# A change to a kernel

A Trainium2 kernel in raw Bass. Each change is traced through the code before it is run; then its result is given, and at the end why.

## The inputs

From the reference program:

~~~python
D_MODEL = 1024
BATCH = 1
SEQ = 256
DEPTH = 2
N_A = DEPTH // 2
N_B = DEPTH - N_A
LRU_WIDTH = D_MODEL
LRU_HEADS = 8
LRU_BLOCK = LRU_WIDTH // LRU_HEADS
LRU_CONV = 4
LRU_C = 8.0
N_HEADS = 8
HEAD_DIM = D_MODEL // N_HEADS
Q_BLOCK = 128
D_FF = 3 * D_MODEL
FFN_CONV = 3
DN_ALPHA = (2 * DEPTH) ** 0.25
DN_BETA = (8 * DEPTH) ** -0.25
LN_EPS = 1e-5
GRID_W = 64
CTX_LEN = 256
A_GROUPS = 4
A_GROUP_DIM = 128
A_WIDTH = A_GROUPS * A_GROUP_DIM
B_WIDTH = 512
CONV_WIDTH = 31
CONV_PAD = (CONV_WIDTH - 1) // 2
AB_IN = A_WIDTH + 2 * B_WIDTH
AB_MIX = A_WIDTH + B_WIDTH
C_HEADS = 4
C_KV_HEADS = 2
C_GROUP = C_HEADS // C_KV_HEADS
C_HEAD_DIM = 128
C_WIDTH = C_HEADS * C_HEAD_DIM
C_KV_WIDTH = C_KV_HEADS * C_HEAD_DIM
D_HEADS = 4
D_NOPE = 128
D_ROPE = 64
D_V = 128
Q_LORA = 384
KV_LORA = 256
D_WIDTH = D_HEADS * D_V
CD_IN = C_WIDTH + 2 * C_KV_WIDTH + Q_LORA + KV_LORA + D_ROPE
CD_MIX = C_WIDTH + D_WIDTH
ROPE_THETA = 10000.0
N_GROUPS = 4
EXPERTS_PER_GROUP = 8
TOP_K = 2
def setup_inputs(seed=0):
    out = dict(first_inputs(seed))
    for name, value in second_inputs(seed + 1).items():
        if name != "x":
            out[name + "_2"] = value
    return out
def setup_inputs(seed=0):
    import zlib
    import numpy as np
    out = dict(_drawn_inputs(seed))
    spreads = {}
    factors = {'lru_b_in': 3.617,
     'lru_conv_b': 4.266,
     'lru_b_gates': 8.0,
     'lru_b_out': 6.014,
     'ffn_conv_b': 6.565,
     'ctx_2': 3.014,
     'norm_mix_g_2': 3.889,
     'conv_b_2': 7.22,
     'conv_norm_g_2': 5.1,
     'q_norm_g_2': 8.0,
     'k_norm_g_2': 8.0,
     'cq_norm_g_2': 8.0,
     'ckv_norm_g_2': 8.0,
     'router_grp_b_2': 8.0,
     'router_exp_b_2': 5.64}
    for name, (base, spread) in spreads.items():
        noise = np.random.default_rng([zlib.crc32(name.encode()), seed]).standard_normal(out[name].shape)
        drawn = base * np.exp(spread * noise) if base else spread * noise
        out[name] = __import__('jax').numpy.asarray(drawn.astype(out[name].dtype))
    for name, factor in factors.items():
        out[name] = (out[name] * factor).astype(out[name].dtype)
    return out
~~~

## The kernel

This version passes the check below. Parts that the changes do not touch are left out, as marked.

~~~python
from contextlib import ExitStack
import numpy as np
import concourse.bass as bass
from concourse import mybir
ALU = mybir.AluOpType
ACT = mybir.ActivationFunctionType
AX = mybir.AxisListType
F32 = mybir.dt.float32
BF16 = mybir.dt.bfloat16
I32 = mybir.dt.int32
ds = bass.ds
P = 128
D = 1024
KT = D // P
S = 256
N2 = 2 * S
NH = 8
FF = 3 * D
CH = 512
NJ = FF // CH
MJ = CH // P
SLOTS = 6
MSLOTS = 6
ALPHA = (2 * 2) ** 0.25
LN_EPS = 1e-5
RMS_EPS = 1e-6
NE = 32
B = 64
NTOK = [2 * S, S]
NBLK = [2 * (((2 * n + NE * B) // B + 1) // 2) for n in NTOK]
CONV = 31
PADC = CONV // 2
GRID_W = 64
LN_MEAN, LN_STD, LN_VAR = 0, 2, 3
VEC = {}
_at = 0
for _name, _cols in [
    ("lru_b_in", 16), ("lru_conv_w", 4 * 8), ("lru_conv_b", 8), ("lru_b_gates", 16), ("lru_a", 8),
    ("lru_b_out", 8), ("ffn_conv_w", 2 * 3 * 48), ("ffn_conv_b", 2 * 48), ("ln_g", 4 * 8),
    ("ln_b", 4 * 8), ("c", 16), ("mod_b", 2 * 48), ("norm_mix_g", 16), ("norm_ffn_g", 16),
    ("conv_w", CONV * 4), ("conv_b", 4), ("conv_norm_g", 4), ("q_g", 1), ("k_g", 1), ("cq_g", 3),
    ("ckv_g", 2), ("final_g", 8),
]:
    VEC[_name] = _at
    _at += _cols
NVEC = _at
TAB = {}
_at = 0
for _name, _cols in [
    ("ident", 128), ("suffix", 128), ("before", 128), ("ones", 128), ("swap", 128), ("dft_d", 256),
    ("cos_l", 512), ("sin_l", 512), ("cos_c", 256), ("sin_c", 256), ("cos_d", 256), ("sin_d", 256),
    ("mask", 512), ("iota", 128), ("thresh", 8),
]:
    TAB[_name] = _at
    _at += _cols
NTAB = _at
def tables():
    t = np.zeros((P, NTAB), np.float32)
    p = np.arange(P)
    put = lambda name, a: t.__setitem__((slice(0, a.shape[0]), slice(TAB[name], TAB[name] + a.shape[1])), a)
    put("ident", np.eye(P))
    put("suffix", (p[:, None] >= p[None, :]).astype(np.float64))
    put("before", (p[:, None] < p[None, :]).astype(np.float64))
    put("ones", np.ones((P, P)))
    put("swap", (p[:, None] == (p[None, :] ^ 1)).astype(np.float64))
    ang = 2 * np.pi * np.outer(p, p) / P
    put("dft_d", np.concatenate([np.cos(ang), np.sin(ang)], 1) / np.sqrt(S * P))
    l = np.arange(S)
    ang = 2 * np.pi * (np.outer(l, l) % S) / S
    both = lambda a: a.reshape(2, P, S).transpose(1, 0, 2).reshape(P, 2 * S)
    put("cos_l", both(np.cos(ang)))
    put("sin_l", both(-np.sin(ang)))
    row, col = (l // GRID_W).astype(np.float32), (l % GRID_W).astype(np.float32)
    for name, dim in (("c", 128), ("d", 64)):
        nf = dim // 4
        inv = (np.float32(10000.0) ** (-np.arange(nf, dtype=np.float32) / np.float32(nf))).astype(np.float32)
        a = np.concatenate([inv[:, None] * row[None], inv[:, None] * col[None]], 0).astype(np.float64)
        cos, sin = np.repeat(np.cos(a), 2, 0), np.repeat(np.sin(a), 2, 0)
        sin[0::2] *= -1
        put("cos_" + name, cos)
        put("sin_" + name, sin)
    k = np.arange(S).reshape(2, P).T
    put("mask", (k[:, :, None] < l[None, None, :]).astype(np.float64).reshape(P, 2 * S))
    put("iota", np.tile(p, (P, 1)).astype(np.float64))
    put("thresh", np.tile(np.arange(8) * B, (P, 1)).astype(np.float64))
    return t
class Chain:
    def __init__(self, eng, sem):
        self.eng, self.sem, self.n, self.turn, self.per, self.start = eng, sem, 0, None, 0, 0
    def mark(self, ins):
        self.n += 1
        ins.then_inc(self.sem, 1)
        return self.n
    def wait(self, n):
        if self.turn is None:
            self.eng.wait_ge(self.sem, n)
        else:
            self.eng.wait_ge(self.sem, self.turn * self.per + n)
    def __call__(self, ins):
        self.wait(self.mark(ins))
    def loop(self, turn, per):
        self.turn, self.per, self.start = turn, per, self.n
    def end_loop(self, turns=None):
        assert self.n - self.start == self.per, (self.n - self.start, self.per)
        self.turn = None
        if turns is not None:
            self.n = self.start + self.per * turns
def build(nc, a):
    ctx = ExitStack()
    with ctx:
        def sb(name, shape, dt=F32):
            return ctx.enter_context(nc.sbuf_tensor(name, shape, dt))
        def sem(name):
            return ctx.enter_context(nc.semaphore(name))
        def sems(name, n):
            return [sem(f"{name}{i}") for i in range(n)]
        ring = sb("ring", [P, MSLOTS, KT * CH])
        X = sb("X", [P, KT, N2])
        H = sb("H", [P, KT, N2])
        S1 = sb("S1", [P, KT, N2])
        S2 = sb("S2", [P, KT, N2])
        S3 = sb("S3", [P, KT, N2])
        vec = sb("vec", [P, NVEC])
        tab = sb("tab", [P, NTAB])
        std = sb("std", [P, 2, N2])
        modv = sb("modv", [P, 2, 48, 2])
        gsv = sb("gsv", [P, 4, KT, 2])
        cs = sb("cs", [P, 16])
        sp = sb("sp", [P, 8, 8])
        rw = sb("rw", [P, 2, KT, 36])
        rb = sb("rb", [1, 2, 36])
        zb = sb("zb", [P, CH], BF16)
        rt = sb("rt", [P, 1024])
        dst = sb("dst", [P, 4, 2], I32)
        plan = sb("plan", [1, 2, 64], I32)
        T = ctx.enter_context(nc.psum_tensor("T", [P, 8, 512], F32))
        def tabv(name, n, off=0, rows=P):
            return tab[0:rows, TAB[name] + off:TAB[name] + off + n]
        def vc(name, i=0, n=1):
            return vec[:, VEC[name] + i:VEC[name] + i + n]
        ident, ones = tabv("ident", P), tabv("ones", P)
        def flat(t):
            return t[:, :, :].rearrange("p a n -> p (a n)")
        def part(t, off, *dims):
            n = int(np.prod(dims))
            v = flat(t)[:, off:off + n]
            if len(dims) == 2:
                return v.rearrange("p (a b) -> p a b", a=dims[0])
            if len(dims) == 3:
                return v.rearrange("p (a b c) -> p a b c", a=dims[0], b=dims[1])
            return v
        x1 = X[:, :, 0:S]
        y_rows = nc.dram_tensor("y_rows", (max(NBLK) * B, D), F32, kind="Internal").ap()
        def cols(w, n0, n):
            return w[:, n0:n0 + n].rearrange("(k p) n -> p k n", p=P)
        chunks, c0 = [], {}
        slot_of, nth, prev, _users = [], [], [], {}
        def add(name, sources, slots):
            c0[name] = len(chunks)
            for src, s_ in zip(sources, slots, strict=True):
                c = len(chunks)
                chunks.append(src)
                slot_of.append(s_)
                users = _users.setdefault(s_, [])
                prev.append(users[-1] if users else None)
                users.append(c)
                nth.append(len(users))
        def ffn_slots(a0, a1):
            return [x for j in range(NJ) for x in ((a0, a1)[j % 2], (a0, a1)[j % 2] + 1, 4, 4, 5)]
# ... lines 170 to 184 left out
        def slot(c, k=KT, n=CH):
            return ring[:, slot_of[c], 0:k * n].rearrange("p (k n) -> p k n", k=k)
        def mslot(s, k=KT, n=CH):
            return ring[:, s, 0:k * n].rearrange("p (k n) -> p k n", k=k)
# ... lines 189 to 199 left out
        def bank(u, n=2 * S):
            return T[:, u % 4, 0:n]
        def pair(u):
            return T[:, u % 4, :].rearrange("p (a n) -> p a n", a=2)
        def take(pe, u):
            if u >= 4:
                pe.wait_ge(free[u % 4], u // 4)
        def got(eng, u):
            eng.wait_ge(full[u % 4], u // 4 + 1)
        def read(eng, u):
            eng.wait_ge(free[u % 4], u // 4 + 1)
# ... lines 211 to 223 left out
        def pipelined(n, base):
            order = [("a", 0), ("a", 1)]
            for i in range(n):
                order.append(("b", i))
                if i >= 1:
                    order.append(("c", i - 1))
                if i + 2 < n:
                    order.append(("a", i + 2))
            order.append(("c", n - 1))
            return order, {key: base + j for j, key in enumerate(order)}
# ... lines 234 to 238 left out
        ln_src, ln_mean, ln_xc, ln_sq, ln_var = sem("ln_src"), sem("ln_mean"), sem("ln_xc"), sem("ln_sq"), sem("ln_var")
        ln_std, ln_nrm, x_ready = sem("ln_std"), sem("ln_nrm"), sem("x_ready")
        f_full, f_id, f_conv, f_gelu = sem("f_full"), sem("f_id"), sem("f_conv"), sem("f_gelu")
        g_ready, g_used = sem("g_ready"), sem("g_used")
        mod_acc_ready, mod_sum, mod_out = sem("mod_acc_ready"), sem("mod_sum"), sem("mod_out")
        mod_row, mod_turned = sem("mod_row"), sem("mod_turned")
        at_ln, at_l, at_e, at_w0, at_w = sem("at_ln"), sem("at_l"), sem("at_e"), sem("at_w0"), sem("at_w")
        gs_ready = sem("gs_ready")
        n_sq, n_ms, n_std, n_nrm, h_ready = sem("n_sq"), sem("n_ms"), sem("n_std"), sem("n_nrm"), sem("h_ready")
        ln_rs, ln_bc, n_rs, n_bc = sem("ln_rs"), sem("ln_bc"), sem("n_rs"), sem("n_bc")
        yc_ready, yn_ready, yb_ready = sem("yc_ready"), sem("yn_ready"), sem("yb_ready")
        act_own, dve_own = sem("act_own"), sem("dve_own")
        s_out = sem("s_out")
        r = {k: sem(k) for k in (
            "ge", "gx", "m_ready", "dest", "planned", "zeroed", "m_full", "sg", "hm", "hT_full", "hT", "xT", "tr",
            "y_full", "m_act", "oh", "oh_own", "y_all", "cb")}
        for k, n in (("landed", MSLOTS), ("y_st", 2), ("cg", 4)):
            r[k] = sems(k, n)
        cd_sq, cd_qk, cd_n, cd_rot = sem("cd_sq"), sem("cd_qk"), sem("cd_n"), sem("cd_rot")
        so_m, so_n = sem("so_m"), sem("so_n")
        block = ctx.enter_context(nc.Block())
        N_CONST, N_LATE = 2, 5
        att_order, att_u = pipelined(NH, u0["att"])
        so_order, so_u = pipelined(16, u0["soft"])
        def first_turn(eng, l):
            return 1 + eng.value_load(plan[0:1, 0, 0:1], min_val=NE // 2 - 1, max_val=NBLK[0] // 2 - 1) if l else 0
        def final_turn(eng, l, t0):
            return t0 + eng.value_load(plan[0:1, l, 0:1], min_val=NE // 2 - 1, max_val=NBLK[l] // 2 - 1)
        def turn_of_layer(i, t0, l):
            return i if l == 0 else nc.s_assert_within(i - t0, 0, NBLK[l] // 2 - 1, skip_runtime_bounds_check_because=
                                                       "the loop runs from t0 over at most that many turns")
        ybr, xp, xbr, gi, gr, av = (part(S1, 0, 8, S), part(S1, 2048, 8, S), part(S2, 0, 8, S),
                                    part(S2, 2048, 8, S), part(S3, 0, 8, S), part(S3, 2048, 8, S))
# ... lines 272 to 278 left out
        U = part(S2, 0, 4, 2, S + 2 * PADC)
# ... lines 280 to 282 left out
        yb = part(S3, 1024, 2, 512)
# ... lines 284 to 291 left out
        def kt8(t, k, n=S):
            return t[:, k, 0:n]
        TT = [NTOK[l] // P for l in range(2)]
        nsq0 = [0, 4, 6, 10, 14, 18]
        ACT_F = ACT.Identity
        @block.sync
        def _(sp_):
# ... lines 299 to 312 left out
            def static(c):
                if prev[c] is not None:
                    released(prev[c])
                src = chunks[c]
                k, n = src.shape[1], src.shape[2]
                sp_.dma_start(slot(c, k, n), src).then_inc(w_landed[slot_of[c]], 16)
            def ffn(l):
# ... lines 320 to 323 left out
                down = down.rearrange("(f p) n -> p f n", p=P)
                def load(i, p, j, peeled=False):
                    src = (up[:, :, ds(i * (2 * CH) + p * CH, CH)], up[:, :, ds(i * (2 * CH) + (p * CH + FF), CH)],
                           mw[:, :, ds(i * (4 * CH) + 2 * p * CH, CH)], mw[:, :, ds(i * (4 * CH) + (2 * p + 1) * CH, CH)],
                           down[:, ds(i * (2 * MJ) + p * MJ, MJ), :])[j]
                    c = base + 5 * p + j
                    if peeled:
                        released(prev[c])
                    else:
                        released(prev[c + 10], i - 1)
                    sp_.dma_start(slot(c, src.shape[1], src.shape[2]), src).then_inc(w_landed[slot_of[c]], 16)
                def pair_of_turns(i, peeled=False):
                    load(i, 0, 0, peeled)
                    if not peeled:
                        load(i - 1, 1, 3)
                    for p, j in ((0, 1), (0, 2), (0, 4), (1, 0), (0, 3), (1, 1), (1, 2), (1, 4)):
                        load(i, p, j, peeled)
# ... lines 341 to 344 left out
            def moe(l):
                weights = (a["exp_w_gate"], a["exp_w_up"], a["exp_w_down"])
                def load(m, w):
                    if m % 3 == 2:
                        src, dst_ = w.rearrange("e (c p a) n -> p (e c) (a n)", c=2, p=P), mslot(m, 2, 2 * D)
                    else:
                        src, dst_ = w.rearrange("e (p k) n -> p (e k n)", p=P), ring[:, m, :]
                    sp_.dma_start(dst_, src).then_inc(r["landed"][m], 16)
                for m in (3, 4, 5, 2, 0, 1):
                    released(max(c for c in _users[m] if c < before_moe[l]))
                    load(m, weights[m % 3][l][m // 3:m // 3 + 1])
                sp_.wait_ge(r["planned"], l + 1)
                t0 = first_turn(sp_, l)
                tl = final_turn(sp_, l, t0)
                def expert_of(i, s):
                    at = turn_of_layer(i, t0, l)
                    return sp_.value_load(plan[0:1, l, ds(at * 2 + (1 + s), 1)], min_val=0, max_val=NE - 1)
                def gate_up(i, s, e):
                    sp_.wait_ge(r["m_full"], 2 * i + (s + 1))
                    for j in range(2):
                        load(3 * s + j, weights[j][l][ds(e, 1)])
                def down(i, s, e):
                    sp_.wait_ge(r["y_full"], 2 * i + (s + 1))
                    load(3 * s + 2, weights[2][l][ds(e, 1)])
                gate_up(t0 + 1, 0, expert_of(t0 + 1, 0))
                with sp_.Fori(t0 + 1, tl) as i:
                    a0, b0 = expert_of(i, 0), expert_of(i, 1)
                    gate_up(i, 1, b0)
                    down(i, 0, a0)
                    gate_up(i + 1, 0, expert_of(i + 1, 0))
                    down(i, 1, b0)
                a0, b0 = expert_of(tl, 0), expert_of(tl, 1)
                gate_up(tl, 1, b0)
                down(tl, 0, a0)
                down(tl, 1, b0)
                if l == 0:
                    sp_.wait_ge(r["y_full"], tl * 2 + 4)
                    for t in range(TT[0]):
                        sp_.wait_ge(r["cg"][t], 32)
            for c in range(0, c0["ffn0"]):
                static(c)
# ... lines 386 to 396 left out
        def _(pe):
            def landed(c):
                pe.wait_ge(w_landed[slot_of[c]], 16 * nth[c])
            def dense(c, n_tiles, rhs, u, width, k_tiles=KT, n=CH, m0=0, ready=None):
# ... lines 401 to 413 left out
            def quarter_sums(x, n, start, stop, bank_=7):
                for q in range(4):
                    ins = pe.matmul(T[32 * q:32 * q + 32, bank_, 0:n // 4], ones[:, 0:32], x[:, q * n // 4:(q + 1) * n // 4],
                                    start=start, stop=stop)
                return ins
            def spread(n, bank_=6):
                for q in range(4):
                    ins = pe.matmul(T[:, bank_, q * n // 4:(q + 1) * n // 4], ident[:, 32 * q:32 * q + 1].to_broadcast([P, P]),
                                    std[:, 1, 0:n // 4], start=True, stop=True)
                return ins
            def keep_busy(n, bank_=5):
                for _ in range(n):
                    pe.matmul(T[:, bank_, :], zb[:, 0:P], zb[:, :], start=True, stop=True)
# ... lines 427 to 451 left out
            def ffn(l):
                base = c0[f"ffn{l}"]
                with pe.Fori(0, NJ // 2) as i:
                    for p in range(2):
                        ca, cb, cd = (base + 5 * p + j for j in (0, 1, 4))
                        wa, wb, wd = slot(ca), slot(cb), slot(cd, MJ, D)
                        def up(m):
                            pe.wait_ge(f_conv, i * 8 + (4 * p + 24 * l + m + 1))
                            for h, w in ((0, wa), (1, wb)):
                                for k in range(KT):
                                    if p == 0 and m == 0 and h == 0:
                                        pe.wait_ge(x_ready, 16 * l + k + 1)
                                    ins = pe.matmul(T[:, m % 2, h * S:(h + 1) * S], w[:, k, m * P:(m + 1) * P],
                                                    x1[:, k, :], start=(k == 0), stop=(k == KT - 1))
                            ins.then_inc(f_full, 1)
                        def down(m):
                            pe.wait_ge(g_ready, i * 8 + (4 * p + 24 * l + m + 3))
                            for d in range(KT):
                                ins = pe.matmul(T[:, 4 + d // 2, (d % 2) * S:(d % 2 + 1) * S], wd[:, m, d * P:(d + 1) * P],
                                                gT[:, m % 2, :], start=False, stop=False, skip_group_check=True)
                            ins.then_inc(g_used, 1)
                        pe.wait_ge(w_landed[slot_of[ca]], i * 16 + 16 * nth[ca])
                        pe.wait_ge(w_landed[slot_of[cb]], i * 16 + 16 * nth[cb])
                        up(0)
                        up(1)
# ... lines 477 to 493 left out
            def norm_sums(r, k_tiles=KT, n=N2, sq=S1, off=0):
                for k in range(k_tiles):
                    if k % 2 == 0:
                        pe.wait_ge(n_sq, nsq0[r] + k // 2 + 1)
                    ins = quarter_sums(sq[:, off + k, 0:n], n, k == 0, k == k_tiles - 1)
                ins.then_inc(n_ms, 1)
            def norm_spread(r, n=N2):
                pe.wait_ge(n_rs, r + 1)
                spread(n).then_inc(n_bc, 1)
            def norm(r, k_tiles=KT, n=N2, sq=S1, off=0):
                norm_sums(r, k_tiles, n, sq, off)
                keep_busy(6)
                norm_spread(r, n)
                keep_busy(6)
# ... lines 508 to 545 left out
            def experts(l):
# ... lines 547 to 549 left out
                    pe.sem_inc(r["y_full"], 2)
                def turn_tokens(i):
                    pe.wait_ge(r["xT"], 2 * i + 1)
                    pe.wait_ge(r["oh"], i + 1)
                    for k in range(KT):
                        for t in range(TT[l]):
                            ins = pe.matmul(T[:, 6 + k // 4, (k % 4) * P:(k % 4 + 1) * P],
                                            hrow[:, t, k * P:(k + 1) * P], onehot[:, t, :],
                                            start=(t == 0), stop=(t == TT[l] - 1))
                    ins.then_inc(r["tr"], 1)
                def up(i, s):
                    pe.wait_ge(r["landed"][3 * s], 16 * i + 16)
                    pe.wait_ge(r["landed"][3 * s + 1], 16 * i + 16)
                    pe.wait_ge(r["xT"], 2 * i + (s + 2))
                    for k in range(KT):
                        for c in range(2):
                            ins = pe.matmul(T[c * B:(c + 1) * B, s, :].rearrange("p (g n) -> p g n", g=2),
                                            xgT[:, k, s * B:(s + 1) * B],
                                            ring[:, 3 * s:3 * s + 2, k * CH + c * 256:k * CH + (c + 1) * 256],
                                            start=(k == 0), stop=(k == KT - 1))
                    ins.then_inc(r["m_full"], 1)
                def turn_hidden(i, s):
                    pe.wait_ge(r["hm"], 2 * i + (s + 1))
                    for j in range(2):
                        ins = pe.transpose(T[:, 2, j * P:(j + 1) * P], hm[:, s, j * P:(j + 1) * P], ident)
                    ins.then_inc(r["hT_full"], 1)
                def down(i, s):
                    pe.wait_ge(r["landed"][3 * s + 2], 16 * i + 16)
                    pe.wait_ge(r["m_act"], 2 * i + (s + 1))
                    pe.wait_ge(r["hT"], 2 * i + (s + 1))
                    wd = mslot(3 * s + 2, MJ, D)
                    for f in range(MJ):
                        off = (f % 2) * P + (f // 2) * B
                        for n in range(2):
                            ins = pe.matmul(T[n * B:(n + 1) * B, 4 + s, :], hT[:, s, off:off + B],
                                            wd[:, f, n * 512:(n + 1) * 512], start=(f == 0), stop=(f == MJ - 1))
                    ins.then_inc(r["y_full"], 1)
                for j in range(1, 5):
                    if 2 * TT[l] >= j:
# ... lines 589 to 608 left out
            def combine(l):
                tt = TT[l]
                pe.wait_ge(r["cb"], 4 + 2 * l)
                per = 4 // tt
                for k in range(KT):
# ... lines 614 to 733 left out
            def out_ab(m, tiles):
                for k in tiles:
                    if k >= 4:
                        pe.wait_ge(yb_ready, k - 3)
                    rhs = S1[:, k, :] if k < 4 else S3[:, k - 4, :]
                    ins = pe.matmul(bank(u + m), slot(c + m // 4)[:, k, (m % 4) * P:(m % 4 + 1) * P], rhs,
                                    start=(k == 0), stop=(k == KT - 1))
                return ins
# ... lines 742 to 836 left out
            for j in range(3):
                take(pe, u + j)
                rhs = qk[:, j, :] if j < 2 else qk[:, 2:4, 0:S]
                out = bank(u + j) if j < 2 else pair(u + j)
                pe.matmul(out, tabv("swap", P), rhs, start=True, stop=True).then_inc(full[(u + j) % 4], 1)
            u = u0["rope_d"]
            read(pe, u0["uq"] + 3)
            for j in range(3):
                take(pe, u + j)
                rhs = part(S2, 2560 + 512 * j, 512)[0:64, :] if j < 2 else kr[0:64, 0:S]
                pe.matmul(bank(u + j, 512 if j < 2 else S)[0:64, :], tabv("swap", 64, rows=64), rhs,
                          start=True, stop=True).then_inc(full[(u + j) % 4], 1)
            keep_busy(28)
            pe.wait_ge(cd_rot, 2)
# ... lines 851 to 885 left out
        def _(act):
            own = Chain(act, act_own)
            A = nc.scalar.activation
            def layer_norm(i):
                for j in range(4):
                    act.wait_ge(ln_xc, 4 * i + j + 1)
                    A(lsq[:, 2 * j:2 * j + 2, :], lxc[:, 2 * j:2 * j + 2, :], ACT.Square).then_inc(ln_sq, 1)
                act.wait_ge(ln_var, i + 1)
                A(std[:, 0, 0:S // 4], T[:, LN_VAR, 0:S // 4], ACT.Sqrt, scale=1.0 / D, bias=LN_EPS).then_inc(ln_std, 1)
                for k in range(KT):
                    act.wait_ge(ln_nrm, 8 * i + k + 1)
                    A(x1[:, k, :], lns[:, k, :], ACT_F, bias=vc("ln_b", 8 * i + k)).then_inc(x_ready, 1)
            def ffn(l):
                with act.Fori(0, NJ // 2) as i:
                    for t, m in ((t, t % 4) for t in range(8)):
                        for h in range(2):
# ... lines 902 to 906 left out
                            A(hab[:, m % 2, h, :], T[:, m % 2, h * S:(h + 1) * S], ACT_F,
                              scale=vec[:, ds(i * 8 + (VEC["ffn_conv_w"] + cw), 1)],
                              bias=vec[:, ds(i * 8 + (VEC["ffn_conv_b"] + cb), 1)]).then_inc(f_id, 1)
                        act.wait_ge(f_conv, i * 8 + (24 * l + t + 3))
                        A(hab[:, m % 2, 0, :], hab[:, m % 2, 0, :], ACT.Gelu_apprx_tanh).then_inc(f_gelu, 1)
                        if m == 3:
                            act.wait_ge(mod_sum, i * 2 + (t // 4 + NJ * l + 1))
                            A(mrow, T[:, 2, :], ACT.Copy).then_inc(mod_row, 1)
            def norm(r, src, k_tiles=KT, n=N2, sq=S1, off=0, wait=None, shift=None):
                for j in range(k_tiles // 2):
                    if wait is not None:
                        wait(2 * j + 1)
                    A(sq[:, off + 2 * j:off + 2 * j + 2, 0:n], src[:, 2 * j:2 * j + 2, 0:n],
# ... lines 920 to 931 left out
            def evac(u, out, n=512, rows=P, in_=None, scale=1.0, func=ACT_F, bias=0.0):
                got(act, u)
                A(out, bank(u, n)[0:rows, :] if in_ is None else in_, func, scale=scale, bias=bias)\
                    .then_inc(free[u % 4], 1)
            def route(l):
                tt = TT[l]
                u = u0[f"lgT{l}"]
                evac(u, lgT[:, 0:tt * P], in_=bank(u, tt * P)[0:36, :])
                nc.scalar.preload_act_table(ACT.Exp)
                for j in range(2 * tt):
                    u = u0[f"rows{l}"] + j
                    evac(u, hrow[:, j // 2, :].rearrange("p (k q) -> p k q", k=KT)[:, :, (j % 2) * 64:(j % 2 + 1) * 64],
                         in_=bank(u).rearrange("p (q k) -> p k q", k=KT))
                act.wait_ge(r["ge"], l + 1)
                A(rt[:, 512:512 + 5 * tt], rt[:, 512:512 + 5 * tt], ACT.Exp).then_inc(r["gx"], 1)
            def experts(l):
                nc.scalar.preload_act_table(ACT.Silu)
                act.wait_ge(r["planned"], l + 1)
                t0 = first_turn(act, l)
                tl = final_turn(act, l, t0)
                if l == 0:
                    for s in range(2):
                        act.sem_inc(r["y_st"][s], 32)
                    act.sem_inc(r["m_act"], 2)
                act.wait_ge(r["zeroed"], 16 * 4)
                def gate(i, s):
                    act.wait_ge(r["m_full"], 2 * i + (s + 3))
                    A(sg[:, s, :], T[:, s, 0:256], ACT.Silu).then_inc(r["sg"], 1)
                def store(i, s):
                    at = turn_of_layer(i, t0, l)
                    act.wait_ge(r["y_st"][s], 32 * i + 32)
                    act.wait_ge(r["y_full"], 2 * i + (s + 3))
                    A(yb[:, s, :], T[:, 4 + s, :], ACT.Copy).then_inc(r["m_act"], 1)
                    act.wait_ge(r["m_act"], 2 * i + (s + 3))
                    for n in range(2):
                        act.dma_start(y_rows[ds(at * (2 * B) + s * B, B), n * 512:(n + 1) * 512],
                                      yb[n * B:(n + 1) * B, s, :]).then_inc(r["y_st"][s], 16)
                gate(t0, 0)
                with act.Fori(t0, tl) as i:
                    gate(i, 1)
                    store(i, 0)
                    gate(i + 1, 0)
                    store(i, 1)
                gate(tl, 1)
                store(tl, 0)
                store(tl, 1)
                for s in range(2):
                    act.wait_ge(r["y_st"][s], tl * 32 + 64)
                act.sem_inc(r["y_all"], 1)
            act.dma_start(x1, a["xT"].rearrange("(k p) n -> p k n", p=P)).then_inc(s_const, 16)
            act.dma_start(vec[:, :], a["vec"]).then_inc(s_const, 16)
            act.wait_ge(s_const, 16 * N_CONST)
            act.dma_start(tab[:, :], a["tab"]).then_inc(s_tab, 16)
            act.wait_ge(s_sp, 1)
            A(sp[:, 1, :], sp[:, 0, :], ACT.Exp, scale=-1.0).then_inc(s_sp, 1)
            act.wait_ge(s_const, 16 * N_CONST)
            A(cs[:, :], vc("c", 0, 16), ACT.Sigmoid).then_inc(s_cs, 1)
            for i in range(4):
                u = u0["lru_x"] + i
                got(act, u)
                for j in range(2):
                    m = 2 * i + j
                    ins = A(xp[:, m, :], pair(u)[:, j, :], ACT_F, bias=vc("lru_b_in", 8 + m))
                ins.then_inc(free[u % 4], 1)
            def gelu_branch(i, u):
                got(act, u)
                for j in range(2):
                    m = 2 * i + j
                    ins = A(ybr[:, m, :], pair(u)[:, j, :], ACT.Gelu_apprx_tanh, bias=vc("lru_b_in", m))
                ins.then_inc(free[u % 4], 1)
# ... lines 1002 to 1101 left out
            for n in range(16 + 2):
                if n < 16:
# ... lines 1104 to 1109 left out
                    A(pp[:, n % 2, :], bank(so_u["a", n]), ACT.Exp, scale=scale, bias=rt[:, 2 * n:2 * n + 1],
                      accum_out=rt[:, 64 + 2 * n:65 + 2 * n]).then_inc(free[so_u["a", n] % 4], 1)
                if n >= 2:
                    h, t = (n - 2) // 2, n % 2
# ... lines 1114 to 1119 left out
        def _(dve):
            own = Chain(dve, dve_own)
            V = nc.vector
            STT = V.scalar_tensor_tensor
            def layer_norm(i):
                dve.wait_ge(ln_mean, i + 1)
                for j in range(4):
                    STT(out=lxc[:, 2 * j:2 * j + 2, :], in0=T[:, LN_MEAN:LN_MEAN + 1, 0:S].to_broadcast([P, 2, S]), scalar=-1.0 / D,
                        in1=lns[:, 2 * j:2 * j + 2, :], op0=ALU.mult, op1=ALU.add).then_inc(ln_xc, 1)
                dve.wait_ge(ln_std, i + 1)
                V.reciprocal(std[:, 1, 0:S // 4], std[:, 0, 0:S // 4]).then_inc(ln_rs, 1)
                dve.wait_ge(ln_bc, i + 1)
                dve.wait_ge(ln_xc, 4 * i + 4)
                for k in range(KT):
                    STT(out=lns[:, k, :], in0=lxc[:, k, :], scalar=vc("ln_g", 8 * i + k), in1=T[:, LN_STD, 0:S],
                        op0=ALU.mult, op1=ALU.mult).then_inc(ln_nrm, 1)
            def residual(units, i):
                for j, u in enumerate(units):
                    got(dve, u)
                    for h in range(2):
                        k = 2 * j + h
                        ins = STT(out=lns[:, k, :], in0=x1[:, k, :], scalar=ALPHA, in1=pair(u)[:, h, :],
                                  op0=ALU.mult, op1=ALU.add)
                    ins.then_inc(free[u % 4], 1)
            def ffn(l):
# ... lines 1145 to 1150 left out
                with dve.Fori(0, NJ // 2) as i:
                    own.loop(i, 2 * (4 * 3 + 30))
                    def mod_steps(p, first, n):
                        for q in range(first, first + n):
                            j, k, v = q // 16, (q // 2) % 8, q % 2
# ... lines 1156 to 1173 left out
                        def tap(h, w, shift):
                            cw = 3 * 48 * l + w * 48 + 24 * h + t
                            return STT(out=hab[:, b, h, shift:S], in0=T[:, b, h * S:(h + 1) * S - shift],
                                       scalar=vec[:, ds(i * 8 + (VEC["ffn_conv_w"] + cw), 1)],
                                       in1=hab[:, b, h, shift:S], op0=ALU.mult, op1=ALU.add)
# ... lines 1179 to 1207 left out
            def norm(r, gain, n=N2, out=H, q=None):
                dve.wait_ge(n_std, r + 1)
                V.reciprocal(std[:, 1, 0:n // 4], std[:, 0, 0:n // 4]).then_inc(n_rs, 1)
                dve.wait_ge(n_bc, r + 1)
                for k in range(KT):
                    for v in range(n // S):
                        ins = STT(out=out[:, k, v * S:(v + 1) * S], in0=X[:, k, v * S:(v + 1) * S],
                                  scalar=gain(k, v), in1=T[:, 6, v * S:(v + 1) * S], op0=ALU.mult, op1=ALU.mult)
                    ins.then_inc(n_nrm, 1)
            def add_gated(u, k, l, which, width, half_=None):
                for v in range(width // S):
                    src = bank(u)[:, v * S:(v + 1) * S] if half_ is None else pair(u)[:, half_, :]
                    ins = STT(out=X[:, k, v * S:(v + 1) * S], in0=src, scalar=modv[:, l, which * 8 + k, v:v + 1],
                              in1=X[:, k, v * S:(v + 1) * S], op0=ALU.mult, op1=ALU.add)
                return ins
            rel = rt[:, 720:728]
            def rows(l, turn, n):
                step = 4 // TT[l]
                for t in range(TT[l]):
                    oh = onehot[:, t, :]
                    V.tensor_scalar(oh, tabv("iota", P), rel[:, t:t + 1], None, ALU.is_equal)\
                        .then_inc(r["oh_own"], step)
                    dve.wait_ge(r["oh_own"], (0 if turn is None else turn * 5) + (n + step * (t + 1)))
                    ins = STT(out=oh, in0=tabv("iota", P), scalar=rel[:, 4 + t:5 + t], in1=oh, op0=ALU.is_equal,
                              op1=ALU.add)
                ins.then_inc(r["oh"], 1)
            def route(l):
                tt = TT[l]
# ... lines 1236 to 1252 left out
                G, E = lg[:, :, 0:4], lg[:, :, 4:36]
# ... lines 1254 to 1280 left out
                nth = NTOK[l] // B
                V.tensor_copy(cnt, bank(u + 1, NE)).then_inc(free[(u + 1) % 4], 1)
                read(dve, u + 1)
                own(V.tensor_tensor(tmp_th(nth), cnt.unsqueeze(2).to_broadcast([P, NE, nth]),
# ... lines 1285 to 1305 left out
                rows(l, first_turn(dve, l) if l else None, -l)
                nb_ = NBLK[l]
                nx = nb_ - NE
                cmp_ = flat(H)[0:1, 0:nx * NE].rearrange("p (b e) -> p b e", b=nx)
                io = tab[0:1, TAB["iota"]:TAB["iota"] + nb_]
                fl = rt[0:1, 880:880 + nb_ + 1]
                for j in range(1, 3):
                    read(dve, u0[f"rows{l}"] + 2 * tt - j)
                own(V.tensor_copy(fl[:, 1:NE + 1], io[:, 0:NE]))
                own(V.tensor_tensor(cmp_, ends[0:1, :].unsqueeze(1).to_broadcast([1, nx, NE]),
                                    io[:, 0:nx].unsqueeze(2).to_broadcast([1, nx, NE]), ALU.is_le))
                own(V.tensor_reduce(fl[:, NE + 1:nb_ + 1].unsqueeze(2), cmp_, AX.X, ALU.add))
                own(V.tensor_scalar(fl[:, NE + 1:nb_ + 1], fl[:, NE + 1:nb_ + 1], float(NE - 1), None, ALU.min))
                own(V.tensor_scalar(cmp_[:, 0, 0:nx // 2], io[:, 0:nx // 2], 2.0, ends[0:1, NE - 1:NE], ALU.mult,
                                    ALU.is_lt))
                own(V.tensor_reduce(fl[:, 0:1], cmp_[:, 0, 0:nx // 2], AX.X, ALU.add))
                own(V.tensor_scalar(fl[:, 0:1], fl[:, 0:1], float(NE // 2 - 1), None, ALU.add))
                V.tensor_copy(plan[0:1, l, 0:nb_ + 1], fl).then_inc(r["planned"], 1)
            def tmp_th(nth):
                return rt[:, 384:384 + NE * nth].rearrange("p (e j) -> p e j", e=NE)
            def experts(l):
                t0 = first_turn(dve, l)
                dve.wait_ge(r["planned"], l + 1)
                tl = final_turn(dve, l, t0)
                def tokens(i, s):
                    if s == 0:
                        dve.wait_ge(r["tr"], i + 1)
                    V.tensor_copy(xgT[:, :, s * B:(s + 1) * B],
                                  T[:, 6:8, :].rearrange("p a (k n) -> p (a k) n", k=4)[:, :, s * B:(s + 1) * B])\
                        .then_inc(r["xT"], 1)
                def gated(i, s):
                    dve.wait_ge(r["sg"], 2 * i + (s + 1))
                    paired = lambda v: v.rearrange("p (q a) -> p a q", a=2)
                    V.tensor_tensor(hm[:, s, :].rearrange("p (a q) -> p a q", a=2), paired(sg[:, s, :]),
                                    paired(T[:, s, 256:512]), ALU.mult).then_inc(r["hm"], 1)
                def hidden(i, s):
                    dve.wait_ge(r["hT_full"], 2 * i + (s + 1))
                    V.tensor_copy(hT[:, s, :], T[:, 2, 0:256]).then_inc(r["hT"], 1)
                tokens(t0, 0)
                tokens(t0, 1)
                with dve.Fori(t0, tl) as i:
                    V.tensor_scalar(rel, rel, -float(P), None, ALU.add).then_inc(r["oh_own"], 1)
                    dve.wait_ge(r["oh_own"], i * 5 + (5 - l))
                    rows(l, i, 5 - l)
                    gated(i, 0)
                    hidden(i, 0)
                    tokens(i + 1, 0)
                    gated(i, 1)
                    tokens(i + 1, 1)
                    hidden(i, 1)
                for s in range(2):
                    gated(tl, s)
                    hidden(tl, s)
            def combine(l):
# ... lines 1360 to 1363 left out
                for t in range(tt):
                    dve.wait_ge(r["cg"][t], 32 * (l + 1))
                    own(V.tensor_scalar(g0[:, t, :], g0[:, t, :], w1[:, t:t + 1], None, ALU.mult))
                    STT(out=g0[:, t, :], in0=g1[:, t, :], scalar=w2[:, t:t + 1], in1=g0[:, t, :],
                        op0=ALU.mult, op1=ALU.add).then_inc(r["cb"], 1)
                per = 4 // tt
                for k in range(KT):
# ... lines 1371 to 1437 left out
            for h in range(NH + 1):
# ... lines 1439 to 1447 left out
                if h >= 1:
                    b = (h - 1) % 2
                    dve.wait_ge(at_w0, h)
                    V.tensor_tensor(zw[:, b, :], zw[:, b, :], mask, ALU.mult).then_inc(at_w, 1)
                if h < NH:
                    b = h % 2
# ... lines 1454 to 1476 left out
            def gated(m):
                u = u0["in_ab"] + 2 * m + 1
                got(dve, u)
                read(dve, u - 1)
                ins = V.tensor_tensor(U[:, m, :, PADC:PADC + S], pair(u),
                                      S1[:, 4 + m, :].rearrange("p (a n) -> p a n", a=2), ALU.mult)
                ins.then_inc(free[u % 4], 1)
                read(dve, u)
            def tap(m, t):
                y = S3[:, m, :].rearrange("p (a n) -> p a n", a=2)
                w = vc("conv_w", 4 * t + m)
                if t == 0:
                    ins = V.tensor_scalar(y, U[:, m, :, 0:S], w, vc("conv_b", m), ALU.mult, ALU.add)
                else:
                    own.wait(last[m])
                    ins = STT(out=y, in0=U[:, m, :, t:t + S], scalar=w, in1=y, op0=ALU.mult, op1=ALU.add)
                if t < CONV - 1:
                    last[m] = own.mark(ins)
                else:
                    ins.then_inc(yc_ready, 1)
# ... lines 1497 to 1601 left out
        def _(pool):
            pool.wait_ge(s_tab, 16)
            for dst_, src in (
                (X[:, :, S:N2], a["ctxT"].rearrange("(k p) n -> p k n", p=P)),
                (rw[:, 0], a["router_w"][0].rearrange("(k p) n -> p k n", p=P)),
                (rw[:, 1], a["router_w"][1].rearrange("(k p) n -> p k n", p=P)),
                (rb[:, 0], a["router_b"][0:1]), (rb[:, 1], a["router_b"][1:2]),
            ):
                pool.dma_start(dst_, src).then_inc(s_late, 16)
            pool.wait_ge(s_zero, 1)
            pool.wait_ge(x_ready, 32)
            zv = zb[:, :].bitcast(F32)
            y_init = y_rows.rearrange("(q p b) (a n) -> q p (b a) n", q=4, p=P, n=CH // 2)
            for q in range(4):
                pool.dma_start(y_init[q], zv.unsqueeze(1).to_broadcast([P, y_init.shape[2], CH // 2]))\
                    .then_inc(r["zeroed"], 16)
            def moe(l):
                tt = TT[l]
                pool.wait_ge(r["zeroed"], 16 * 4)
                pool.wait_ge(r["dest"], l + 1)
                pool.wait_ge(r["y_all"], l + 1)
                g = [part(S1, 0, 4, D), part(S2, 0, 4, D)]
                for t in range(tt):
                    for k in range(2):
                        pool.indirect_dma_start(g[k][:, t, :], None, y_rows,
                                                bass.IndirectOffsetOnAxis(ap=dst[:, t, k:k + 1], axis=0))\
                            .then_inc(r["cg"][t], 16)
            moe(0)
            moe(1)
            pool.wait_ge(n_nrm, 8 * 5)
            src = H[:, :, 0:S]
            pool.dma_start(a["out"].rearrange("(k p) n -> p k n", p=P), src).then_inc(s_out, 16)
            pool.wait_ge(s_out, 16)
def kernel(**inputs):
    import numpy as _np
    import concourse.bacc as _bacc
    from concourse import mybir as _mybir
    from concourse.bass_utils import run_bass_kernel_spmd as _run
    g = {k: _np.ascontiguousarray(v) for k, v in inputs.items()}
    def tiles(v):
        return v.reshape(-1, 128).T
# ... lines 1643 to 1661 left out
    aps = {k: nc.dram_tensor("in_" + k, v.shape, _mybir.dt.from_np(v.dtype), kind="ExternalInput").ap()
           for k, v in arrays.items()}
    aps["out"] = nc.dram_tensor("out", (1024, 256), _mybir.dt.float32, kind="ExternalOutput").ap()
# ... lines 1665 to 1668 left out
~~~

## The check

Each version is built for the chip and then run in the instruction-level simulator with its race detector on. The run must end, and the outputs must be finite and agree with the reference within bounds. A version can fail by a data race, a semaphore race, a deadlock, NaN or inf, wrong values, a read of memory that it has not written, or a refusal by the build. The simulator fills memory that was never written with NaN and refuses most reads of bytes that still belong to an earlier tile.

## Change 1, to the kernel above

~~~diff
--- before.py
+++ after.py
@@ -21,6 +21,7 @@
 MJ = CH // P
 SLOTS = 6
 MSLOTS = 6
+ALONE = 14
 ALPHA = (2 * 2) ** 0.25
 LN_EPS = 1e-5
 RMS_EPS = 1e-6
@@ -49,7 +50,7 @@
 for _name, _cols in [
     ("ident", 128), ("suffix", 128), ("before", 128), ("ones", 128), ("swap", 128), ("dft_d", 256),
     ("cos_l", 512), ("sin_l", 512), ("cos_c", 256), ("sin_c", 256), ("cos_d", 256), ("sin_d", 256),
-    ("mask", 512), ("iota", 128), ("thresh", 8),
+    ("mask", 512), ("iota", 128), ("thresh", 8), ("row_at", 2),
 ]:
     TAB[_name] = _at
     _at += _cols
@@ -83,6 +84,7 @@
     put("mask", (k[:, :, None] < l[None, None, :]).astype(np.float64).reshape(P, 2 * S))
     put("iota", np.tile(p, (P, 1)).astype(np.float64))
     put("thresh", np.tile(np.arange(8) * B, (P, 1)).astype(np.float64))
+    put("row_at", np.stack([p % B, 2 * (p % B) + p // B], 1).astype(np.float64))
     return t
 class Chain:
     def __init__(self, eng, sem):
@@ -133,6 +135,7 @@
         rt = sb("rt", [P, 1024])
         dst = sb("dst", [P, 4, 2], I32)
         plan = sb("plan", [1, 2, 64], I32)
+        rows_to = sb("rows_to", [P, 2 * ALONE], I32)
         T = ctx.enter_context(nc.psum_tensor("T", [P, 8, 512], F32))
         def tabv(name, n, off=0, rows=P):
             return tab[0:rows, TAB[name] + off:TAB[name] + off + n]
@@ -251,8 +254,8 @@
         s_out = sem("s_out")
         r = {k: sem(k) for k in (
             "ge", "gx", "m_ready", "dest", "planned", "zeroed", "m_full", "sg", "hm", "hT_full", "hT", "xT", "tr",
-            "y_full", "m_act", "oh", "oh_own", "y_all", "cb")}
-        for k, n in (("landed", MSLOTS), ("y_st", 2), ("cg", 4)):
+            "y_full", "m_act", "oh", "oh_own", "y_to", "y_all", "cb")}
+        for k, n in (("landed", MSLOTS), ("y_out", 2), ("y_sc", 2), ("y_st", 4), ("cg", 4)):
             r[k] = sems(k, n)
         cd_sq, cd_qk, cd_n, cd_rot = sem("cd_sq"), sem("cd_qk"), sem("cd_n"), sem("cd_rot")
         so_m, so_n = sem("so_m"), sem("so_n")
@@ -948,35 +951,52 @@
                 nc.scalar.preload_act_table(ACT.Silu)
                 act.wait_ge(r["planned"], l + 1)
                 t0 = first_turn(act, l)
-                tl = final_turn(act, l, t0)
+                ql = final_turn(act, l, 0)
+                tl = t0 + ql
                 if l == 0:
-                    for s in range(2):
-                        act.sem_inc(r["y_st"][s], 32)
+                    for s in range(4):
+                        act.sem_inc(r["y_st"][s], 32 * (ALONE + 1))
                     act.sem_inc(r["m_act"], 2)
                 act.wait_ge(r["zeroed"], 16 * 4)
                 def gate(i, s):
                     act.wait_ge(r["m_full"], 2 * i + (s + 3))
                     A(sg[:, s, :], T[:, s, 0:256], ACT.Silu).then_inc(r["sg"], 1)
-                def store(i, s):
-                    at = turn_of_layer(i, t0, l)
-                    act.wait_ge(r["y_st"][s], 32 * i + 32)
+                def hand_over(q, s, first=False):
+                    i = t0 + q
+                    if not first:
+                        act.wait_ge(r["y_sc"][s], 16 * q + 16 * ALONE * l)
                     act.wait_ge(r["y_full"], 2 * i + (s + 3))
                     A(yb[:, s, :], T[:, 4 + s, :], ACT.Copy).then_inc(r["m_act"], 1)
                     act.wait_ge(r["m_act"], 2 * i + (s + 3))
+                    act.sem_inc(r["y_out"][l], 1)
+                def store(q, s):
+                    i = t0 + q
+                    act.wait_ge(r["y_sc"][s], 16 * ALONE * (l + 1))
+                    act.wait_ge(r["y_st"][2 * l + s], 32 * q + 32)
+                    act.wait_ge(r["y_full"], 2 * i + (s + 3))
+                    A(yb[:, s, :], T[:, 4 + s, :], ACT.Copy).then_inc(r["m_act"], 1)
+                    act.wait_ge(r["m_act"], 2 * i + (s + 3))
+                    at = nc.s_assert_within(q, ALONE, NBLK[l] // 2 - 1, skip_runtime_bounds_check_because=
+                                            "the loop runs over at most that many turns")
                     for n in range(2):
                         act.dma_start(y_rows[ds(at * (2 * B) + s * B, B), n * 512:(n + 1) * 512],
-                                      yb[n * B:(n + 1) * B, s, :]).then_inc(r["y_st"][s], 16)
+                                      yb[n * B:(n + 1) * B, s, :]).then_inc(r["y_st"][2 * l + s], 16)
+                def turn(q, out, **how):
+                    gate(t0 + q, 1)
+                    out(q, 0, **how)
+                    gate(t0 + q + 1, 0)
+                    out(q, 1, **how)
                 gate(t0, 0)
-                with act.Fori(t0, tl) as i:
-                    gate(i, 1)
-                    store(i, 0)
-                    gate(i + 1, 0)
-                    store(i, 1)
+                turn(0, hand_over, first=True)
+                with act.Fori(1, ALONE) as q:
+                    turn(q, hand_over)
+                with act.Fori(ALONE, ql) as q:
+                    turn(q, store)
                 gate(tl, 1)
-                store(tl, 0)
-                store(tl, 1)
+                store(ql, 0)
+                store(ql, 1)
                 for s in range(2):
-                    act.wait_ge(r["y_st"][s], tl * 32 + 64)
+                    act.wait_ge(r["y_st"][2 * l + s], 32 * ql + 64)
                 act.sem_inc(r["y_all"], 1)
             act.dma_start(x1, a["xT"].rearrange("(k p) n -> p k n", p=P)).then_inc(s_const, 16)
             act.dma_start(vec[:, :], a["vec"]).then_inc(s_const, 16)
@@ -1321,6 +1341,11 @@
                 own(V.tensor_reduce(fl[:, 0:1], cmp_[:, 0, 0:nx // 2], AX.X, ALU.add))
                 own(V.tensor_scalar(fl[:, 0:1], fl[:, 0:1], float(NE // 2 - 1), None, ALU.add))
                 V.tensor_copy(plan[0:1, l, 0:nb_ + 1], fl).then_inc(r["planned"], 1)
+                n, io, to = 2 * ALONE, TAB["iota"], rt[:, 936:936 + 2 * ALONE]
+                own(V.tensor_scalar(to, tab[:, io:io + n], float(2 * B), tabv("row_at", 1, 1), ALU.mult, ALU.add))
+                own(V.tensor_scalar(cnt, cnt, tabv("row_at", 1), float(2 ** 20), ALU.is_le, ALU.mult))
+                own(V.tensor_tensor(to, to, cnt[:, 0:n], ALU.add))
+                V.tensor_copy(rows_to[:, :], to).then_inc(r["y_to"], 1)
             def tmp_th(nth):
                 return rt[:, 384:384 + NE * nth].rearrange("p (e j) -> p e j", e=NE)
             def experts(l):
@@ -1615,9 +1640,16 @@
             for q in range(4):
                 pool.dma_start(y_init[q], zv.unsqueeze(1).to_broadcast([P, y_init.shape[2], CH // 2]))\
                     .then_inc(r["zeroed"], 16)
+            y_halves = y_rows.rearrange("r (h n) -> (r h) n", h=2)
             def moe(l):
                 tt = TT[l]
                 pool.wait_ge(r["zeroed"], 16 * 4)
+                pool.wait_ge(r["y_to"], l + 1)
+                for b in range(2 * ALONE):
+                    pool.wait_ge(r["y_out"][l], b + 1)
+                    pool.indirect_dma_start(y_halves, bass.IndirectOffsetOnAxis(ap=rows_to[:, b:b + 1], axis=0),
+                                            yb[:, b % 2, :], None, bounds_check=2 * B * max(NBLK) - 1, oob_is_err=False)\
+                        .then_inc(r["y_sc"][b % 2], 16)
                 pool.wait_ge(r["dest"], l + 1)
                 pool.wait_ge(r["y_all"], l + 1)
                 g = [part(S1, 0, 4, D), part(S2, 0, 4, D)]
~~~

### Trace

1. The diff, hunk by hunk.
   - `ALONE = 14` is added; table `row_at` takes two columns of `tab` and is filled in `tables()`.
   - SBUF tensor `rows_to` [P, 28] I32 is added.
   - Semaphores: `y_to`, `y_out`×2 and `y_sc`×2 are new; `y_st` grows from 2 to 4.
   - ACT `experts`: `store` splits into `hand_over` (turns 0..13) and `store` (turns 14..ql), with loops counted by `q` within the layer.
   - DVE `route`: four operations on `rt[:, 936:964]`, `cnt` and `rows_to`.
   - Pool `moe`: 28 indirect scatters from `yb` into `y_halves`, a view of `y_rows`.

2. Space. The five big tensors take 5×16384 = 81920 bytes and the ring 98304, together 180224. `vec` has 827 columns, 3308 bytes. `tab` has 3594, 14376 bytes. Then std 4096, modv 768, gsv 256, cs 64, sp 256, rw 2304, rb 288, zb 1024, rt 4096, dst 32, plan 512, rows_to 112. The total is 211716. The Trainium skill's SBUF page gives about 208 KiB usable, so about 1,100 bytes remain.

3. Turn counts. `NBLK` is 48 for layer 0 ((1024+2048)//64 = 48) and 40 for layer 1. `fl[:, 0:1]` is a count plus `NE // 2 - 1`, so ql is at least 15, with maximum 23 or 19. `Fori(1, ALONE)` runs q = 1..13, since the end is exclusive (the old code peeled `tl`). `Fori(ALONE, ql)` runs at least q = 14, and the peeled `ql` follows. No turn is missed or doubled: 0, 1..13, 14..ql-1, ql. The `gate` sequence is gate(t0,0), then (q,1),(q+1,0) per turn, then gate(tl,1), with tl = t0+ql, as before.

4. `m_act` and `y_full`. `m_act` starts at 2 and each Copy adds 1, so after turn i, side s, it holds 2i+s+3. Both new functions wait for exactly that, with `i = t0 + q`. For layer 1, t0 = 1 + plan[0,0,0], so the cumulative counts continue. PE's and SP's waits see the same increments.

5. `y_out`. `act.sem_inc(r["y_out"][l], 1)` is a sequencer instruction, which the Trainium skill's PSUM page says is no completion signal for earlier engine work. Does it fire before `yb` is written? The line before it is `act.wait_ge(r["m_act"], 2 * i + (s + 3))`, met by the Copy's own completion. Order is (q,0),(q,1), so b = 2q+s and `y_out >= b + 1` matches: b=0 waits 1, b=13 (q=6, s=1) waits 14, b=27 waits 28. The increments per layer number 28 on a semaphore of its own.

6. `y_sc`. Each scatter adds 16 to `y_sc[b % 2]`. Before rewriting side s on turn q, ACT waits `16 * q + 16 * ALONE * l`. q=1 waits 16 (b=s done), q=7 waits 112, q=13 waits 208; layer 1, q=1 waits 240 = 224+16. The next scatter on a side needs a later `y_out`, so at most one is in flight per semaphore; partial counts from two transfers cannot mix. `store` waits 224·(l+1), all fourteen of its side.

7. `first=True` omits the wait. Layer 0 has no earlier `yb` reader from this code. In layer 1 the last readers under the name `yb` are layer 0's final stores, and `act.wait_ge(r["y_st"][2 * l + s], 32 * ql + 64)` was met for both sides before layer 0 ended. Pool's layer 0 scatters were observed complete by `store`. These readers of `yb` are therefore ordered in ACT's own stream.

8. `y_st`. All four start at 32·15 = 480. Store q=14 waits 32·14+32 = 480 and passes; it adds 32, making 512, which is what q=15 waits for. After ql the value is 480+32·(ql−13) = 32·ql+64, the final wait. For ql = 15 that is 544, for ql = 23 it is 800. The two DMAs of a store must both land before the next store's wait.

9. Indices. Old placement: partition n·64+b of `yb` goes to row block·64+b, half n. In `y_halves` row number r·2+h, that is block·128 + 2·(p%64) + p//64. `to` is iota·128 plus `row_at` column 1, the same number; `tabv("row_at", 1, 1)` has n=1, off=1. Block 27 ends at 27·128+127 = 3583, within 6143. ACT's direct stores begin at block 28, half-row 3584, so the two ranges do not meet. That matters because `store(14, 0)` waits only for `y_sc[0]` while scatter 27 may still run.

10. The mask. `cnt <= p % B` gives 2^20, which pushes empty rows above `bounds_check=6143` with `oob_is_err=False`. Are skipped rows ever gathered? `fl[:, 1:NE+1]` is iota, so block b<32 is the first block of expert b and a row holds a token only if p%64 is below the expert's count. Whether `cnt` still holds plain counts here, and where the ranks of `dst` are formed, lies in left-out lines of `route`; the printed copy from `bank(u + 1, NE)` and its comparison with block thresholds fit a count on every partition. Values up to 1052159 are exact in fp32 and cast to I32. Indices are unique within a scatter, as the Trainium skill's DMA page requires.

11. DVE chain. The read of `row_at` is covered by the same `tab` load as iota. `to` occupies rt columns 936..963; `fl` ends at 880+49 = 929, and `rel` and `tmp_th` lie below. Other uses of those columns, if any, are in omitted lines. Each of the first three operations is waited through `own` before the next; the last increments `y_to`. Mixing an immediate with a [P,1] scalar appears also in `2.0, ends[0:1, NE - 1:NE]`. Rebinding `n` and `io` comes after their last printed use.

12. `rows_to` reuse. Could layer 1's rewrite overtake layer 0's scatters? DVE's combine waits `cg`, whose gathers follow `y_all`, which follows the complete `y_sc` on both sides. Pool's `y_to >= l + 1` then guards the new indices. The same chain orders layer 1's scatters after layer 0's gathers from `y_rows`, since those gathers are met before layer 1's `route`.

13. Gathers after scatters. `y_all` is raised after both sides' `y_sc` and `y_st` waits, and Pool waits for it. Zeroing is waited on Pool and on ACT. DVE writes `yb` nowhere in between in the printed expert code.

14. Deadlock check. Pool needs `zeroed`, `y_to` and `y_out`; ACT needs `y_sc`, which needs `y_out` of an earlier turn only. DVE raises `y_to` before its `experts` work. There is no cycle. A scatter whose rows are all skipped must still raise `y_sc`; the semaphore count belongs to the DMA's completion on 16 engines, and the Trainium skill does not say otherwise for skipped rows.

15. Weighing. No fault follows from the printed lines. The riskiest access is the scatter into `y_rows` with another scatter or a direct store in flight; disjoint half-rows close it, and for `yb` the `y_sc[s]` wait does. What remains open is a race detector that takes a scatter's target as the whole tensor, and the hidden content of `cnt`. The forecast is a pass, with a data race as the next likeliest result.

Verdict before the run: it passes the check (chance of passing: 70 in 100).

### Result

The version passed the check. It also gave the right result on a Trainium2 chip.

## Why change 1 passed

A near version failed with a data race:

~~~text
RaceCondition: Single-core race (core 0)
WRITE(rt) without proper synchronization with prior op READ(rt) which is DVE instruction #1113, but this WRITE is only synchronized with DVE instructions through #1112.
Prior Instruction I-8154 : DVE TensorCopy wait:S[dve_own]>=749 out=[dt.int32@plan_set:[[128, 1], [1, 49]]] in=[dt.float32@rt_set+880:[[1024, 1], [1, 49]]]  update:S[planned]++1
[cut]
~~~

From that version to this one:

~~~diff
--- before.py
+++ after.py
@@ -952,8 +952,9 @@
                 act.wait_ge(r["planned"], l + 1)
                 t0 = first_turn(act, l)
-                tl = final_turn(act, l, t0)
+                ql = final_turn(act, l, 0)
+                tl = t0 + ql
                 if l == 0:
                     for s in range(4):
-                        act.sem_inc(r["y_st"][s], 32)
+                        act.sem_inc(r["y_st"][s], 32 * (ALONE + 1))
                     act.sem_inc(r["m_act"], 2)
                 act.wait_ge(r["zeroed"], 16 * 4)
@@ -972,5 +973,5 @@
                     i = t0 + q
                     act.wait_ge(r["y_sc"][s], 16 * ALONE * (l + 1))
-                    act.wait_ge(r["y_st"][2 * l + s], 32 * q + (32 - 32 * ALONE))
+                    act.wait_ge(r["y_st"][2 * l + s], 32 * q + 32)
                     act.wait_ge(r["y_full"], 2 * i + (s + 3))
                     A(yb[:, s, :], T[:, 4 + s, :], ACT.Copy).then_inc(r["m_act"], 1)
@@ -990,5 +991,4 @@
                 with act.Fori(1, ALONE) as q:
                     turn(q, hand_over)
-                ql = tl - t0
                 with act.Fori(ALONE, ql) as q:
                     turn(q, store)
@@ -997,5 +997,5 @@
                 store(ql, 1)
                 for s in range(2):
-                    act.wait_ge(r["y_st"][2 * l + s], 32 * ql + (64 - 32 * ALONE))
+                    act.wait_ge(r["y_st"][2 * l + s], 32 * ql + 64)
                 act.sem_inc(r["y_all"], 1)
             act.dma_start(x1, a["xT"].rearrange("(k p) n -> p k n", p=P)).then_inc(s_const, 16)
@@ -1342,5 +1342,5 @@
                 own(V.tensor_scalar(fl[:, 0:1], fl[:, 0:1], float(NE // 2 - 1), None, ALU.add))
                 V.tensor_copy(plan[0:1, l, 0:nb_ + 1], fl).then_inc(r["planned"], 1)
-                n, io, to = 2 * ALONE, TAB["iota"], rt[:, 880:880 + 2 * ALONE]
+                n, io, to = 2 * ALONE, TAB["iota"], rt[:, 936:936 + 2 * ALONE]
                 own(V.tensor_scalar(to, tab[:, io:io + n], float(2 * B), tabv("row_at", 1, 1), ALU.mult, ALU.add))
                 own(V.tensor_scalar(cnt, cnt, tabv("row_at", 1), float(2 ** 20), ALU.is_le, ALU.mult))
~~~

The easiest place to break is the new DVE tail of `route`. `V.tensor_copy(plan[0:1, l, 0:nb_ + 1], fl)` increments `planned` and is not passed through `own`, so no DVE wait ahead of the tail covers its read of `rt`; DVE's wait on `planned` comes only later, in `experts`. The next instruction writes `to`. The line that keeps this right is `rt[:, 936:936 + 2 * ALONE]`: columns 936 to 963, while `fl` for layer 0 occupies 880 to 928, and 880 to 920 for layer 1. Nothing shared needs ordering.

The near version had `rt[:, 880:880 + 2 * ALONE]`, columns 880 to 907, all inside `fl`. Its message names the prior read: I-8154, a TensorCopy from `rt_set+880` with 49 elements, updating `planned`, DVE instruction #1113; the write is synchronized only through #1112. The cut message does not print the writer; likely it is the first `V.tensor_scalar(to, ...)`. The rule, from the message, is that program order on DVE alone does not satisfy the checker for a write over an unawaited read. Whether that overlap would harm a chip was not run. In the earlier kernel no printed write to `rt` follows the copy in `route`.

The trace in hindsight. The forecast was right. Step 11 decided it: "`to` occupies rt columns 936..963; `fl` ends at 880+49 = 929" is correct with 929 as the exclusive end. It did not say why the gap matters, that the copy to `plan` is outside `own`; step 15 ranked the scatters as riskiest instead.



Step 10 rested on left-out `route` lines for the content of `cnt`. Step 11 did so for other uses of those `rt` columns, step 12 for the order of `combine` and the next `route`. Step 14 guessed that skipped rows still complete the count. The simulator run settles these doubts for the checker, including scatter against direct store, and the right result on a chip supports completion with skipped rows there; whether any scatter had all its rows skipped is not shown.

To carry over. When instructions are appended after a copy that signals another engine through its own semaphore, compare the columns they write with the columns that copy reads: where the ranges are not disjoint, a wait that covers that copy's completion, or an explicit drain, is needed before the write.
